# A change to a kernel

A Trainium2 kernel in raw Bass. Each change is traced through the code before it is run; then its result is given, and at the end why.

## The inputs

From the reference program:

~~~python
D_MODEL = 1024
BATCH = 1
SEQ = 1024
DEPTH = 2
CTX_LEN = 256
GRID_W = 64
SWA_HEADS = 4
SWA_KV_HEADS = 2
SWA_HEAD_DIM = 64
SWA_WINDOW = 128
SWA_BLOCK = 128
DN_HEADS = 4
DN_HEAD_DIM = 64
DN_CONV = 5
DN_CHUNK = 64
RET_HEADS = 4
RET_QK_DIM = 32
RET_V_DIM = 64
RET_CHUNK = 64
MLA_HEADS = 4
MLA_Q_RANK = 256
MLA_KV_RANK = 128
MLA_NOPE_DIM = 64
MLA_ROPE_DIM = 32
MLA_V_DIM = 64
MLA_BLOCK = 128
D_FF = 4 * D_MODEL
ROPE_BASE = 10000.0
NORM_EPS = 1e-6
LN_EPS = 1e-5
DEEPNORM_ALPHA = (2 * DEPTH) ** 0.25
DEEPNORM_BETA = (8 * DEPTH) ** -0.25
SWA_Q = SWA_HEADS * SWA_HEAD_DIM
SWA_KV = SWA_KV_HEADS * SWA_HEAD_DIM
DN_W = DN_HEADS * DN_HEAD_DIM
RET_QK = RET_HEADS * RET_QK_DIM
RET_V = RET_HEADS * RET_V_DIM
MLA_OUT = MLA_HEADS * MLA_V_DIM
MIX_WIDTH = SWA_Q + DN_W + RET_V + MLA_OUT
IN_SPLITS = (SWA_Q, SWA_KV, SWA_KV, 3 * DN_W, DN_W, 4 * DN_HEADS, RET_QK, RET_QK, RET_V, RET_V,
             MLA_Q_RANK, MLA_KV_RANK, MLA_ROPE_DIM)
IN_WIDTH = sum(IN_SPLITS)
~~~

The reference program's inputs, by name, type and shape:

~~~text
x: float32 [1, 1024, 1024]
c: float32 [1, 1024]
ctx: float32 [1, 256, 1024]
c_ctx: float32 [1024]
ada_w: float32 [2, 1024, 6144]
ada_b: float32 [2, 6144]
w_in: float32 [2, 1024, 2736]
swa_sink: float32 [2, 4]
dn_conv_w: float32 [2, 5, 768]
dn_a_log: float32 [2, 2, 4]
dn_dt_bias: float32 [2, 2, 4]
dn_norm_g: float32 [2, 64]
ret_log1m_gamma: float32 [2, 2, 4]
ret_norm_g: float32 [2, 256]
mla_q_norm: float32 [2, 256]
mla_w_uq: float32 [2, 256, 384]
mla_kv_norm: float32 [2, 128]
mla_w_ukv: float32 [2, 128, 512]
w_out: float32 [2, 1024, 1024]
ln1_g: float32 [2, 1024]
ln1_b: float32 [2, 1024]
w_ff1: float32 [2, 1024, 4096]
w_ff2: float32 [2, 4096, 1024]
ln2_g: float32 [2, 1024]
ln2_b: float32 [2, 1024]
~~~

## The kernel

This version passes the check below. Parts that the changes do not touch are left out, as marked.

~~~python
from contextlib import ExitStack, contextmanager
import numpy as np
import concourse.bass as bass
from concourse import mybir
ALU = mybir.AluOpType
ACT = mybir.ActivationFunctionType
AX = mybir.AxisListType
F32 = mybir.dt.float32
F32R = mybir.dt.float32r
P = 128
DM = 1024
KT = DM // P
NCTX, NLAT = 256, 1024
NTOK = NCTX + NLAT
NT = NTOK // P
# ... lines 16 to 18 left out
H = 4
# ... lines 20 to 30 left out
PREP_HALVES, OUT_HALVES = 11, 4
# ... lines 32 to 35 left out
HALF_AT = [n for n, kind in enumerate(STREAM) if kind == "half"]
# ... lines 37 to 42 left out
def chunk_params():
    at, out = 0, {}
# ... lines 45 to 106 left out
def spread(ap, axis, n):
    shape = list(ap.shape)
    shape.insert(axis, n)
    return ap.unsqueeze(axis).broadcast_to(shape)
class Lane:
    def __init__(self, eng, name, sems, book):
        self.e, self.name, self.sems, self.book = eng, name, sems, book
        self.seen, self.at = {}, {}
        self.i, self.times, self.loops, self.n, self.base, self.phase = None, 1, 0, 0, 0, 0
    def nth(self, name, k=1, per=0):
        v = self.seen.get(name, 0) + k
        return v + self.i * per if per and self.i is not None else v
    def passed(self, name, n):
        self.seen[name] = self.seen.get(name, 0) + n
    def tally(self, name, n=1):
        key = (self.phase, name)
        self.book["new"][key] = self.book["new"].get(key, 0) + n * self.times
        return n
    def link(self, ins):
        self.n += 1
        ins.then_inc(self.sems["chain_" + self.name], 1)
        v = self.base + self.n
        if self.i is not None:
            v = v + self.i * self.book["links"].get((self.name, self.loops), 1)
        self.e.wait_ge(self.sems["chain_" + self.name], v)
# ... lines 132 to 150 left out
    def barrier(self):
# ... lines 152 to 158 left out
        self.seen = dict(self.at)
SEM_NAMES = [
# ... lines 161 to 163 left out
    "prod", "evac_act", "evac_dve", "relu", "sq_done", "ln_mean", "ln_centred", "ln_square", "ln_var", "ln_root",
    "ln_sum", "ln_moved", "out_free", "ln_scaled", "fold", "h_seg", "x_seg",
    "z_mm", "z_sb", "ss", "rstd", "normed", "cT_mm", "cT_sb", "up_mm", "up_v", "qk_roped", "qkT_mm", "qkT_sb",
    "exped", "weighed", "y_done", "scores", "rowmax", "probs", "pT_mm", "pT_act", "pv", "yT_mm", "yT_sb",
    "tables", "s_norm", "s_y", "s_sink",
# ... lines 169 to 177 stand in the diff
    with ExitStack() as ctx:
        sb = lambda name, shape: ctx.enter_context(nc.sbuf_tensor(name, shape, F32))
        ps = ctx.enter_context(nc.psum_tensor("ps", [P, 8, 512], F32))
        sems = {n: ctx.enter_context(nc.semaphore(n)) for n in SEM_NAMES}
        cshape = {"ident": 128, "tri": 256, "upto": 256, "ones": 128, "rel": 256, "age": 256,
                  "left": 2, "heads_diag": 256, "pick": 2, "rope": NT * 128}
        consts = sb("consts", [P, sum(cshape.values())])
        cst, at = {}, 0
# ... lines 186 to 188 left out
        ident, ones = cst["ident"], cst["ones"]
        two = lambda n_: cst[n_].rearrange("p (a b) -> p a b", a=2)
        tri, upto, rel, age = (two(n_) for n_ in ("tri", "upto", "rel", "age"))
# ... lines 192 to 198 left out
        small = sb("small", [P, 168])
        shapes = {"Xn": [P, KT * NTOK], "Hn": [P, KT * NTOK], "Yn": [P, KT * NTOK], "ring": [P, 2, KT * CW], "temp": [P, 10448]}
        with ExitStack() as once:
            Xn, Hn, Yn, ring, temp = (once.enter_context(nc.sbuf_tensor(n, s_, F32)) for n, s_ in shapes.items())
        Xn_r, Hn_r, Yn_r, ring_r, temp_r = (ctx.enter_context(nc.sbuf_tensor(n + "_parts", s_, F32R)) for n, s_ in shapes.items())
# ... lines 204 to 208 left out
        def cut(region, base, *shape):
            n = int(np.prod(shape))
            ap = region[:, base:base + n]
            if len(shape) == 2:
                ap = ap.rearrange("p (a b) -> p a b", a=shape[0])
            if len(shape) == 3:
                ap = ap.rearrange("p (a b c) -> p a b c", a=shape[0], b=shape[1])
            return ap, base + n
        SH1, SC1, G1, SH2, SC2, G2 = (8 * j for j in range(6))
        ss = small[:, 0:8]
        rs = small[:, 8:16]
        nsink = small[:, 32:36]
        rowneg, den, rden = (small[:, 64 + 8 * j:72 + 8 * j] for j in range(3))
        lg_ret = small[:, 36:44]
        lg_row = small[:, 44:46]
# ... lines 224 to 231 stand in the diff
        musum = small[:, 128:132]
        m_z, a0 = cut(temp, 0, 2, 256)
        m_qk, a1 = cut(temp, a0, 2, H * 96)
        m_cT, a2 = cut(temp, a1, 2, 256)
# ... lines 236 to 248 left out
        m_k, b0 = cut(Yn, 0, H, NTOK)
        m_v, b1 = cut(Yn, b0, NT, 256)
# ... lines 251 to 259 left out
        for _ in range(3):
# ... lines 261 to 284 left out
        r_qs, _ = cut(temp, 0, 2, 2, P)
# ... lines 286 to 292 left out
        PADDED = NTOK + 8
        raw, i0 = cut(temp, 0, 6, PADDED)
        d_z, i1 = cut(temp, i0, NT, 256)
        d_ab, i2 = cut(temp, i1, NT, 16)
        assert i1 == AB_AT and i2 <= 10448
# ... lines 298 to 305 stand in the diff
        cv_y, _ = cut(Yn, 2 * NTOK, PADDED - 4)
        ringf = ring[:].rearrange("p a b -> p (a b)")
        n_sq, l1 = cut(ringf, 0, 4, NTOK)
        n_sel = ringf[:, l1:l1 + 641]
        n_gather, l2 = cut(ringf, l1, 4, 32)
        n_widen, l2 = cut(ringf, l2, 4, P)
# ... lines 312 to 318 stand in the diff
            for n_ in ("lower", "upper", "step", "first"):
                b[n_], r0_ = cut(ringf, r0_, H, 64)
            for n_ in ("at", "qkd", "inv"):
                b[n_] = []
                for _ in range(2):
                    half_, r0_ = cut(ringf, r0_, H, P)
                    b[n_].append(half_)
# ... lines 326 to 339 stand in the diff
        H_lo, _ = cut(Hn_r, 0, KT, NTOK)
        G_hi, _ = cut(Xn_r, 0, KT, NTOK)
        Y_lo, _ = cut(Yn_r, 0, KT, NTOK)
        U = Y[:, 0:FW // P, :]
# ... lines 344 to 349 left out
        ln_r, _ = cut(temp, 2048, 3, 512)
        squares, _ = cut(temp, 0, KT, NTOK)
# ... lines 352 to 371 left out
        def gate_buffers(region):
            out, at_ = {}, 0
# ... lines 374 to 389 left out
        def swa_plan(L):
# ... lines 391 to 396 left out
            first = {}
# ... lines 398 to 400 left out
            plan = [(what, n_, 0) for n_ in range(3) for what in ("scores", "soft")]
# ... lines 402 to 431 left out
        def latent_chunks(units):
            chunks = [(n_, k, min(k + 4, latent_keys(t))) for n_, (t, h) in enumerate(units) for k in range(0, latent_keys(t), 4)]
            first = [[c[0] for c in chunks].index(n_) for n_ in range(len(units))] + [len(chunks)]
            return chunks, first
        def latent_ada(L):
            at_ = {}
            for c in range(len(ADA_WITH[L])):
                for step, what in enumerate((("rows", 2 * c), ("rows", 2 * c + 1), ("cond", c))):
                    at_[5 * c + 2 + step if c else (-2, -1, 1)[step]] = what
            return at_
        def latent_users(L):
            units = latent_units(L)
            chunks, first = latent_chunks(units)
            at_, users = latent_ada(L), []
            for n_ in range(-2, len(units)):
                mine = [("turn", c) for c in range(first[n_], first[n_ + 1])] if n_ >= 0 else []
                users += mine[:2] + ([at_[n_]] if n_ in at_ else []) + mine[2:]
# ... lines 449 to 454 stand in the diff
        def scan_plan():
            both = lambda what, s_, lv=0: [(what, s_, 0, lv), (what, s_, 1, lv)]
            one = lambda what, s_, q: [(what, s_, q, 0)]
# ... lines 458 to 464 stand in the diff
                then = lambda what, q: one(what, s_ + 2, q) if s_ + 2 < NT else []
# ... lines 466 to 474 stand in the diff
            return plan
        block = ctx.enter_context(nc.Block())
        def start(lane):
            for n_, k_ in CREDITS[lane.name].items():
# ... lines 479 to 510 left out
        def _(sp):
# ... lines 512 to 531 left out
            for L in range(DEPTH):
                mine = HALF_AT[(PREP_HALVES + OUT_HALVES) * L:(PREP_HALVES + OUT_HALVES) * (L + 1)]
                first = 0 if L == 0 else HALF_AT[PREP_HALVES + OUT_HALVES]
# ... lines 535 to 550 left out
                            sp.dma_start(d["kept"][:, ks, lo - NCTX:hi - NCTX], X[:, ks, lo:hi]).then_inc(sems[f"x_part_{2 * c + b}"], 16)
# ... lines 552 to 559 left out
                    sp.dma_start(X[:, :, NCTX:NTOK], d["kept"]).then_inc(sems["x_back"], 16)
# ... lines 561 to 583 left out
        def _(pe):
# ... lines 585 to 636 left out
            def ada_turn(bank):
                pe.wait_ge(sems["ada_kept"], state["rows"])
                for s_ in range(2):
                    kept = chunk_at(state["chunk"] - 2 + s_)[:, 0:512]
# ... lines 641 to 689 left out
                        pe.wait_ge(sems["qkT_sb"], nth("qkT_sb", y - 1))
# ... lines 691 to 767 left out
            def swa_attention(L):
                units, chunks, first, plan = swa_plan(L)
                group = [slice(0, 64), slice(64, 128)]
                flat = [ps[:, 2 * g:2 * g + 2, :].rearrange("p a b -> p (a b)") for g in range(2)]
                for what, n_, ci in plan:
                    t, j = units[n_]
                    keys, side = swa_keys(t)
                    if what == "scores":
                        if n_:
                            pe.wait_ge(sems["rowmax"], nth("rowmax", 2 * n_))
                        at_ = 0
# ... lines 779 to 818 left out
                            pe.wait_ge(sems["qkT_sb"], nth("qkT_sb", v - 1))
# ... lines 820 to 822 left out
            def retention():
                for i in range(3 * NT + 3):
# ... lines 825 to 839 left out
                            pe.wait_ge(sems["qkT_sb"], nth("qkT_sb", v))
# ... lines 841 to 858 left out
                    if 0 <= s_ < NT:
                        t = ret_order[s_]
                        if s_ == 0:
                            pe.wait_ge(sems["qkT_sb"], nth("qkT_sb", NT))
                        else:
                            pe.wait_ge(sems["probs"], nth("probs", s_))
                        for h in range(H):
                            rows = slice(32 * h, 32 * h + 32)
# ... lines 867 to 917 left out
            def dn_norm():
                def turns(base, first_bank, pairs_):
                    for c in pairs_:
                        if base == 2 and c == 0:
                            pe.wait_ge(sems["d_norm"], nth("d_norm", 8))
                        if c >= 2:
                            pe.wait_ge(sems["qkT_sb"], nth("qkT_sb", c - 1 + (NT // 2 if base == 2 else 0)))
# ... lines 925 to 928 left out
                def widen(x_):
                    for s_ in range(4):
                        rows = slice(32 * s_, 32 * s_ + 32)
# ... lines 932 to 938 left out
                for x_, j in enumerate(NORM_ORDER):
# ... lines 940 to 943 left out
                    for s_, (lo, hi) in enumerate(norm_segments):
                        m = pe.matmul(ps[32 * s_:32 * s_ + 32, 0, 0:320], n_gather[:, j, :], n_sq[:, j, lo:hi], start=(x_ == 0), stop=(x_ == 3),
                                      skip_group_check=True)
                m.then_inc(sems["d_sum"], tally("d_sum"))
                turns(4, 4, (4,))
                pe.wait_ge(sems["rstd"], nth("rstd", 1))
                widen(0)
                widen(1)
# ... lines 952 to 957 stand in the diff
                for what, s_, q, lv in scan_plan():
                    b, now, tile = sc[q], s_ % 2, scan_tiles[s_][q]
                    at_, inv, cols = b["at"][now], b["inv"][now], slice(tile * P, (tile + 1) * P)
                    pair, prod, tail = ps[:, q, :], ps[:, 2 + q, :], ps[:, 4 + q, :]
                    upper = b["first"] if lv == 1 else b["upper"]
# ... lines 963 to 986 stand in the diff
                        if s_:
                            pe.wait_ge(sems[f"u_lower{q}"], nth(f"u_lower{q}", 6 * s_))
                            pe.wait_ge(sems[f"u_upper{q}"], nth(f"u_upper{q}", 5 * s_))
                        for h in range(H):
# ... lines 991 to 1000 stand in the diff
                            pe.wait_ge(sems[f"u_full{q}"], nth(f"u_full{q}", s_))
                        pe.wait_ge(sems[f"u_lower{q}"], nth(f"u_lower{q}", 6 * s_ + lv))
                        for h in range(H):
                            for r in blocks:
                                m = pe.matmul(prod[r, of(h)], at_[r, h, r], b["lower"][r, h, :], start=True, stop=True, skip_group_check=True)
                        m.then_inc(sems[f"u_ymm{q}"], tally(f"u_ymm{q}"))
                    if what == "u":
                        pe.wait_ge(sems[f"u_ysb{q}"], nth(f"u_ysb{q}", 5 * s_ + lv))
                        if lv > 1:
                            pe.wait_ge(sems[f"u_upper{q}"], nth(f"u_upper{q}", 5 * s_ + lv - 1))
# ... lines 1011 to 1017 left out
                        m.then_inc(sems[f"u_umm{q}"], tally(f"u_umm{q}"))
                    if what == "x":
                        for q_ in range(2):
                            pe.wait_ge(sems[f"u_lower{q_}"], nth(f"u_lower{q_}", 6 * s_ + 6))
                        for h in range(H):
                            for q_ in range(2):
# ... lines 1024 to 1026 left out
                                if h == H - 1:
                                    m.then_inc(sems[f"u_xmm{q_}"], tally(f"u_xmm{q_}"))
                    if what == "z":
                        for q_ in range(2):
                            pe.wait_ge(sems[f"u_xsb{q_}"], nth(f"u_xsb{q_}", s_ + 1))
                            pe.wait_ge(sems[f"u_upper{q_}"], nth(f"u_upper{q_}", 5 * s_ + 5))
# ... lines 1033 to 1248 left out
        def _(act):
# ... lines 1250 to 1254 left out
            def flat(ap):
                return ap.rearrange("p a b -> p (a b)")
# ... lines 1257 to 1333 left out
                        .then_inc(sems["qkT_sb"], tally("qkT_sb"))
            def swa_attention(L):
                units, chunks, first, plan = swa_plan(L)
                for what, n_, ci in plan:
                    t, j = units[n_]
                    n_k = len(swa_keys(t)[0])
                    if what == "soft":
                        pair = swa_pair(n_)
                        for g in range(2):
                            at_ = slice(pair.start + g, pair.start + g + 1)
# ... lines 1344 to 1356 left out
            def latent_attention(L):
                units = latent_units(L)
                chunks, first = latent_chunks(units)
                n_units, ada_at, users = len(units), latent_ada(L), latent_users(L)
                def exps(n_):
# ... lines 1362 to 1364 left out
                    at_ = slice(n_ % 8, n_ % 8 + 1)
# ... lines 1366 to 1370 left out
                def turned(c):
                    _, k0, k1 = chunks[c]
                    act.wait_ge(sems["pT_mm"], nth("pT_mm", c + 1))
                    A(m_pT[:, k0:k1, :], ps[:, users[("turn", c)][0], 0:(k1 - k0) * P].rearrange("p (a b) -> p a b", b=P), ACT.Copy)\
                        .then_inc(sems["pT_act"], tally("pT_act"))
# ... lines 1376 to 1407 left out
                        m.then_inc(sems["qkT_sb"], tally("qkT_sb"))
# ... lines 1409 to 1415 left out
                    act.wait_ge(sems["sk"], nth("sk", 1))
# ... lines 1417 to 1446 left out
                        A(r_qkT[:, 1, tile_cols(v)], ps[:, 2, P:2 * P], ACT.Copy).then_inc(sems["qkT_sb"], tally("qkT_sb"))
# ... lines 1448 to 1459 left out
            def dn_project():
# ... lines 1461 to 1479 left out
                for t in range(NT):
# ... lines 1481 to 1483 left out
                    A(d_z[:, t, :], ps[:, 4 + t % 2, 0:256], ACT.Copy).then_inc(sems["z_sb"], tally("z_sb"))
                ln.passed("c_y", 6)
                ln.passed("z_mm", NT)
            def dn_norm():
                ab = d_ab.rearrange("p t (q a h) -> p t q a h", q=2, a=2)
                def turned(c):
                    act.wait_ge(sems["qkT_mm"], nth("qkT_mm", c + 1))
                    if c < NT // 2:
                        out, bank, scale = kv_tok[:, 2 * c:2 * c + 2, 256:512], 4 + c % 2, 0.5
                    else:
                        c -= NT // 2
                        out, bank, scale = kv_tok[:, 2 * c:2 * c + 2, 0:256], 6 + c % 2, 1.0
                    A(out, ps[:, bank, :].rearrange("p (t c) -> p t c", t=2), ACT.Copy, scale=scale).then_inc(sems["qkT_sb"], tally("qkT_sb"))
                for j in (2, 3):
                    A(n_sq[:, j, :], raw[:, j, 0:NTOK], ACT.Square).then_inc(sems["sq_done"], tally("sq_done"))
# ... lines 1499 to 1501 left out
                A(nega, par["a_log"], ACT.Exp)
                ln.link(A(flat(d_w), flat(d_w), ACT.Exp))
                for q in range(2):
                    m = A(d_bt[:, :, 4 * q:4 * q + 4], ab[:, :, q, 1, :], ACT.Tanh, scale=0.5)
                m.then_inc(sems["dn_gates2"], tally("dn_gates2"))
                act.wait_ge(sems["d_sum"], nth("d_sum", 1))
                A(n_root, ps[:, 0, 0:320], ACT.Sqrt, bias=n_eps, scale=1.0).then_inc(sems["d_root"], tally("d_root"))
                for c in range(2, NT // 2):
# ... lines 1510 to 1524 stand in the diff
                        if what == "seed" and s_:
                            act.wait_ge(sems[f"u_xmm{q}"], nth(f"u_xmm{q}", s_))
                        A(flat(b["lower"]), ps[:, q, 0:256], ACT.Copy).then_inc(sems[f"u_lower{q}"], tally(f"u_lower{q}"))
                        if lv in (1, 2, 3, 4):
                            A(flat(b["upper"]), ps[:, q, 256:512], ACT.Copy).then_inc(sems[f"u_upper{q}"], tally(f"u_upper{q}"))
                        if lv == 5:
                            if s_ >= 2:
                                act.wait_ge(sems[f"u_vmm{q}"], nth(f"u_vmm{q}", s_ - 1))
                            for r in blocks:
                                m = A(b["inv"][s_ % 2][r, :, r], ps[r, q, 256:512].rearrange("p (h c) -> p h c", h=H), ACT.Copy)
                            m.then_inc(sems[f"u_upper{q}"], tally(f"u_upper{q}"))
                    if what == "x":
                        for q_ in range(2):
                            off = blocks[1 - q_]
                            act.wait_ge(sems[f"u_xmm{q_}"], nth(f"u_xmm{q_}", s_ + 1))
                            A(flat(sc[q_]["step"])[off], ps[off, 2 + q_, 0:256], ACT.Copy, scale=-1.0).then_inc(sems[f"u_xsb{q_}"], tally(f"u_xsb{q_}"))
# ... lines 1541 to 1546 left out
                    if what == "w":
                        act.wait_ge(sems[f"u_wmm{q}"], nth(f"u_wmm{q}", s_ + 1))
                        A(b["wt"], ps[:, 4 + q, 0:256], ACT.Copy, scale=-1.0).then_inc(sems[f"u_wsb{q}"], tally(f"u_wsb{q}"))
            def gate(g_, L):
# ... lines 1551 to 1555 left out
                A(flat(g_["th"]), flat(g_["z"]), ACT.Tanh, scale=0.5).then_inc(sems["g_tanh"], tally("g_tanh"))
# ... lines 1557 to 1732 left out
        def _(dve):
# ... lines 1734 to 1737 left out
            TT, TS, STT = dve.tensor_tensor, dve.tensor_scalar, dve.scalar_tensor_tensor
            def flat(ap):
                return ap.rearrange("p a b -> p (a b)")
# ... lines 1741 to 1842 left out
            def swa_attention(L):
                units, chunks, first, plan = swa_plan(L)
                flat_ = [ps[:, 2 * g:2 * g + 2, :].rearrange("p a b -> p (a b)") for g in range(2)]
                for what, n_, ci in plan:
                    t, j = units[n_]
                    keys, side = swa_keys(t)
                    n_k, pair = len(keys), swa_pair(n_)
                    if what == "soft":
# ... lines 1851 to 1853 left out
                        for g in range(2):
                            at_ = slice(pair.start + g, pair.start + g + 1)
# ... lines 1856 to 1868 left out
            def latent_attention(L):
                units = latent_units(L)
                n_units, ada_at, users = len(units), latent_ada(L), latent_users(L)
                def rowmax(n_):
                    t, h = units[n_]
                    base = latent_scores(n_, t)[0]
                    at_ = slice(n_ % 8, n_ % 8 + 1)
                    dve.wait_ge(sems["scores"], nth("scores", n_ + 1))
                    dve.tensor_reduce(rowneg[:, at_], m_flat[:, base:base + latent_keys(t) * P], AX.X, ALU.min).then_inc(sems["rowmax"], tally("rowmax"))
                def divide(n_):
                    t, h = units[n_]
                    at_ = slice(n_ % 8, n_ % 8 + 1)
# ... lines 1881 to 1921 left out
            def retention():
                x = lambda ap, h: ap.rearrange("p (h a c) -> p h a c", h=h, a=2)
                hd = lambda ap: ap.rearrange("p (h c) -> p h c", h=H)
# ... lines 1925 to 1929 left out
                        TS(lg_row, lg_row, -1.0, 1.0, ALU.mult, ALU.add).then_inc(sems["sk"], tally("sk"))
# ... lines 1931 to 1937 left out
                        dve.sem_inc(sems["r_ready"], tally("r_ready"))
# ... lines 1939 to 1991 left out
            def normed(n_):
                hd = lambda ap: ap.rearrange("p (h c) -> p h c", h=H)
                dve.wait_ge(sems["rstd"], nth("rstd", n_ + 1))
                link(TT(hd(r_oc[:, n_ % 2, :]), hd(r_oc[:, n_ % 2, :]), spread(rs2[:, 4 * (n_ % 2):4 * (n_ % 2) + 4], 2, 64), ALU.mult))
                STT(r_oc[:, n_ % 2, :], r_oc[:, n_ % 2, :], 0.5, r_g[:, n_, :], ALU.mult, ALU.mult).then_inc(sems["normed"], tally("normed"))
            def dn_project():
# ... lines 1998 to 2006 left out
                for j in range(6):
                    for n_ in range(3 * j, 3 * j + 3):
                        if n_ % 2:
# ... lines 2010 to 2012 left out
                            TS(raw[:, j, lo + off:hi + off], ps[:, n_ % 4, 0:hi - lo], 1.0, None, ALU.mult).then_inc(sems["evac_dve"], tally("evac_dve"))
# ... lines 2014 to 2019 left out
                    for k in range(5):
                        src = raw[:, j, k:k + width]
                        w_ = taps[:, j, k:k + 1]
                        m = TS(cv_y, src, w_, None, ALU.mult) if k == 0 else STT(cv_y, src, w_, cv_y, ALU.mult, ALU.add)
                        link(m)
                    dve.sem_inc(sems["c_y"], tally("c_y"))
                silu(5)
                ln.passed("prod", 18)
# ... lines 2028 to 2033 stand in the diff
                link(TS(flat(d_w), flat(d_x), -1.0, None, ALU.mult))
                link(TT(flat(d_w), flat(d_w), flat(d_x), ALU.min))
                dve.sem_inc(sems["dn_gates"], tally("dn_gates"))
                for j in (0, 1):
                    TT(n_sq[:, j, :], raw[:, j, 0:NTOK], raw[:, j, 0:NTOK], ALU.mult).then_inc(sems["d_sq"], tally("d_sq"))
                TS(flat(d_x), flat(d_x), 0.0, None, ALU.max)
                dve.wait_ge(sems["dn_gates2"], nth("dn_gates2", 1))
                TS(flat(d_bt), flat(d_bt), 1.0, 0.5, ALU.add, ALU.mult)
                TS(flat(d_w), flat(d_w), 1.0, None, ALU.add).then_inc(sems["dn_gates"], tally("dn_gates"))
# ... lines 2043 to 2045 left out
                for x_, j in enumerate(NORM_ORDER):
                    for s_, (lo, hi) in enumerate(norm_segments):
                        dve.wait_ge(sems["d_wide"], nth("d_wide", n_ + 1))
                        TT(raw[:, j, lo:hi], raw[:, j, lo:hi], ps[:, s_, 0:320], ALU.mult).then_inc(sems["d_norm"], tally("d_norm"))
                        n_ += 1
# ... lines 2051 to 2076 stand in the diff
                        dve.wait_ge(sems[f"u_dt{q}"], nth(f"u_dt{q}", s_ + 1))
                        if s_ >= 2:
# ... lines 2079 to 2093 stand in the diff
                        dve.wait_ge(sems[f"u_kept{q}"], nth(f"u_kept{q}", s_ + 1))
                        for e in range(2):
                            rows = slice(64 * e, 64 * e + 64)
                            TT(b["S"][rows, :, rows], b["kept"].rearrange("p (j c) -> p j c", j=2)[rows, :, rows], tail[rows, 0:P].rearrange("p (j c) -> p j c", j=2), ALU.add)
                        link(TT(flat(b["o"]), tail[:, 256:512], flat(b["o"]), ALU.add))
                        link(TT(d_o[:, tile, :], d_o[:, tile, :], flat(b["o"]), ALU.add))
                        dve.sem_inc(sems[f"u_done{q}"], tally(f"u_done{q}"))
            def gate(g_):
                heads, th = (lambda ap, n: ap.rearrange("p (h c) -> p h c", h=n)), flat(g_["th"])
# ... lines 2103 to 2107 left out
                TS(g_["root"], g_["root"], 1.0 / 64, EPS, ALU.mult, ALU.add).then_inc(sems["g_veps"], tally("g_veps"))
# ... lines 2109 to 2121 left out
            def add_gated(L, n_, bank, cols, gate_):
                add_block(L, bank, n_ // len(cols), *cols[n_ % len(cols)], gate_).then_inc(sems["evac_dve"], tally("evac_dve"))
# ... lines 2124 to 2336 left out
        def _(pool):
# ... lines 2338 to 2340 left out
            TT, TS, COPY = pool.tensor_tensor, pool.tensor_scalar, pool.tensor_copy
# ... lines 2342 to 2378 left out
            def retention():
                hd = lambda ap: ap.rearrange("p a (h c) -> p a h c", h=H)
                pool.wait_ge(sems["tables"], nth("tables", 2))
                for t in range(NT):
                    pool.wait_ge(sems["qk_roped"], nth("qk_roped", t + 1))
                    TT(hd(r_kzs[:, :, tile_cols(t)]), hd(spread(r_k[:, t, :], 1, 2)), spread(zeta, 3, 32), ALU.mult).then_inc(sems["r_kz"], tally("r_kz"))
                pool.wait_ge(sems["r_ready"], nth("r_ready", 1))
                pool.wait_ge(sems["qkT_sb"], nth("qkT_sb", NT))
                for s_ in range(NT + 1):
                    if s_ < NT:
                        if s_ >= 2:
                            pool.wait_ge(sems["pv"], nth("pv", s_ - 1))
                        TT(r_qs[:, s_ % 2, :, :], spread(r_qkT[:, 0, tile_cols(ret_order[s_])], 1, 2), r_xi, ALU.mult).then_inc(sems["r_stage"], tally("r_stage"))
# ... lines 2392 to 2396 left out
            def swa_mask():
                link(pool.memset(s_mask[:, P:4 * P], 0.0))
                COPY(s_mask[:, 0:P], upto[:, 0, :])
                COPY(s_mask[:, 4 * P:5 * P], upto[:, 1, :])
            def swa_attention(L):
                units, chunks, first, plan = swa_plan(L)
                for what, n_, ci in plan:
                    if what == "soft":
                        t, j = units[n_]
                        n_k = len(swa_keys(t)[0])
                        if n_ >= 3:
                            pool.wait_ge(sems["pT_mm"], nth("pT_mm", first[n_ - 2]))
# ... lines 2409 to 2417 stand in the diff
                for q in range(2):
                    pool.memset(sc[q]["S"], 0.0)
# ... lines 2420 to 2428 stand in the diff
                for full in sc[0]["inv"]:
# ... lines 2430 to 2438 stand in the diff
                            pool.wait_ge(sems[f"u_umm{q}"], nth(f"u_umm{q}", 6 * s_ - 4))
                        for r in (slice(0, 64), slice(64, P)):
# ... lines 2441 to 2460 stand in the diff
                    link(TT(by(half_hi[s]), by(half[s]), spread(ones, 1, HALF // P), ALU.mult))
                    TT(half_lo[s], half[s], half_hi[s].bitcast(F32), ALU.subtract).then_inc(sems["split"], tally("split"))
                cols = tokens(L)
                for s in (ready_first(L), 1 - ready_first(L)):
# ... lines 2465 to 2468 left out
                for c, (lo, hi) in enumerate(cols):
# ... lines 2470 to 2543 left out
def pack_params(w, L):
    rows = lambda a: np.broadcast_to(np.ravel(a)[None, :], (P, np.size(a)))
# ... lines 2546 to 2560 left out
def kernel(**inputs):
# ... lines 2562 to 2581 left out
    def program(book):
        nc = _bacc.Bacc("TRN2", target_bir_lowering=False, num_devices=1)
        d = {k: nc.dram_tensor("in_" + k, v.shape, F32, kind="ExternalInput").ap() for k, v in arrays.items()}
        d["kept"] = nc.dram_tensor("kept_x", (P, KT, NLAT), F32, kind="Internal").ap()
# ... lines 2586 to 2595 left out
~~~

## The check

Each version is built for the chip and then run in the instruction-level simulator with its race detector on. The run must end, and the outputs must be finite and agree with the reference within bounds. A version can fail by a data race, a semaphore race, a deadlock, NaN or inf, wrong values, a read of memory that it has not written, or a refusal by the build. The simulator fills memory that was never written with NaN and refuses most reads of bytes that still belong to an earlier tile. The race detector takes semaphore waits and drains, with what follows from them, as order. Queue order serves between TensorE's matmuls and transposes, except in the row-tile case below; on another engine it does not order a compute instruction's write after an earlier compute instruction's read, whatever the distance. It also counts as data races, when nothing orders them, two engines on one PSUM bank and 32-partition quadrant, reads included; two matmuls from different row tiles of one tiling mode into one bank and quadrant; and two Pool instructions in which different Q7 cores both read or both write the same 16 partitions, the cores being counted from each operand's start partition. A wait on an engine's compute instruction covers its earlier compute instructions. Most reads of SBUF or PSUM bytes last written under another tensor's name are refused, padding included.

## Change 1, to the kernel above

~~~diff
--- before.py
+++ after.py
@@ -169,9 +169,9 @@
     "r_kz", "r_kv", "r_state", "r_stage", "r_o",
     "g_tanh", "g_veps", "g_rstd", "g_y",
     "c_y", "sel_in", "d_wide", "dn_ready", "d_sq", "d_sum", "d_root", "d_norm", "dn_gates",
-    "dn_gates2", "r_ready", "sk",
+    "dn_gates2", "dn_gate_mm", "dn_gate_sb", "r_ready", "sk",
 ] + [f"{n}{d}" for d in range(2) for n in (
-    "u_stage", "u_g", "u_arg", "u_dt", "u_gram", "u_first", "u_ymm", "u_ysb", "u_umm", "u_lower", "u_upper", "u_xmm", "u_xsb",
+    "u_g", "u_arg", "u_dt", "u_gram", "u_first", "u_ymm", "u_ysb", "u_umm", "u_lower", "u_upper", "u_xmm", "u_xsb",
     "u_zmm", "u_full", "u_keg", "u_wmm", "u_wsb", "u_vmm", "u_vsb", "u_omm", "u_done", "u_at", "u_kt", "u_kept")]
 CREDITS = {"pe": {}, "dve": {}, "act": {}, "pool": {}}
 def build(nc, d, book):
@@ -224,8 +224,6 @@
         zeta = small[:, 46:54].rearrange("p (a b) -> p a b", a=2)
         gch = small[:, 54:56]
         nega = small[:, 56:64]
-        gc = [small[:, 64 + 8 * j:72 + 8 * j] for j in range(2)]
-        tl = [small[:, 104 + 12 * j:116 + 12 * j] for j in range(2)]
         ss2 = small[:, 136:144]
         rs2 = small[:, 144:152]
         mhalf = small[:, 160:168]
@@ -298,8 +296,11 @@
         d_o = temp[:, 4 * PADDED:4 * PADDED + NT * 256].rearrange("p (t c) -> p t c", t=NT)
         kv_tok, j0 = cut(Hn, 0, NT, 512)
         levels, j1 = cut(Hn, j0, 2, SCAN_MASKS, 64)
-        d_lg, j5 = cut(Hn, j1 + PADDED - 4, NT, 8)
-        d_bt, j6 = cut(Hn, j5, NT, 8)
+        d_lg, gap = cut(Hn, j1, H, 32)
+        g_row, gap = cut(Hn, gap, 2, P)
+        g_tok, gap = cut(Hn, gap, H, 32)
+        g_exp, gap = cut(Hn, gap, 3, P)
+        d_bt, j6 = cut(Hn, j1 + PADDED - 4, NT, 8)
         d_x, j7 = cut(Hn, j6, NT, 8)
         d_w, j8 = cut(Hn, j7, NT, 8)
         norm_segments = [(320 * s_, 320 * s_ + 320) for s_ in range(4)]
@@ -312,7 +313,7 @@
         n_eps, l3 = cut(ringf, l2, 1)
         n_root, l4 = cut(ringf, l3, 320)
         assert l4 <= 2 * KT * CW
-        sc, y0, r0_, gap = [], 2 * NTOK, 0, j1
+        sc, y0, r0_ = [], 2 * NTOK, 0
         spare = j8
         for q_ in range(2):
             b = {}
@@ -326,14 +327,9 @@
             for n_ in ("keg", "kt", "wt", "vn"):
                 b[n_], y0 = cut(Yn, y0, 256)
             b["o"], y0 = cut(Yn, y0, H, 64)
-            b["gm"], gap = cut(Hn, gap, H, P)
             b["ex"], spare = cut(Hn, spare, H, P)
             b["S"], spare = cut(Hn, spare, 2, P)
             b["kept"], spare = cut(Hn, spare, 256)
-            b["egt"] = []
-            for _ in range(3):
-                e_, spare = cut(Hn, spare, 12)
-                b["egt"].append(e_)
             sc.append(b)
         assert y0 <= 4 * NTOK and r0_ <= 8192 and gap <= j1 + PADDED - 4 and spare <= KT * NTOK
         H_hi, _ = cut(temp_r, 0, KT, NTOK)
@@ -449,6 +445,10 @@
             return {of: (5 + i % 2, users[i - 2] if i >= 2 else None) for i, of in enumerate(users)}
         def rows_ahead(L):
             return 4 + 2 * sum(len(calls) for calls in ADA_WITH[:L])
+        def gate_col(q, t):
+            return 16 * q + t
+        def gate_exp(kind, q, t):
+            return g_exp[:, kind, :].rearrange("p (h n) -> p h n", h=H)[:, :, gate_col(q, t)]
         scan_tiles = [(s_, CT - 1 - s_) for s_ in range(CT)] + [(CT + s_, NT - 1 - s_) for s_ in range(NT - CT)]
         def scan_banks(s_, q):
             return (4, 5) if (s_, q) == (0, 1) else (6, 7)
@@ -458,7 +458,7 @@
             plan = []
             for what in ("gsum", "arg", "exp", "gram", "at", "first"):
                 plan += both(what, 0)
-            plan += both("gm", 1) + one("gsum", 1, 0) + both("seed", 0)
+            plan += one("gsum", 1, 0) + both("seed", 0)
             for s_ in range(NT):
                 late = lambda what, q: one(what, s_ - 1, q) if s_ else []
                 soon = lambda what, q: one(what, s_ + 1, q) if s_ + 1 < NT else []
@@ -466,9 +466,9 @@
                 y, u = (lambda lv, w_=w_: both(w_, s_, lv) for w_ in "yu")
                 plan += late("w", 0) + y(1) + late("w", 1) + late("kept", 0) + late("kept", 1) + soon("arg", 0)
                 plan += late("v", 0) + soon("exp", 0) + u(1) + y(2) + late("o", 0) + both("keg", s_) + soon("gram", 0)
-                plan += u(2) + late("out", 0) + soon("at", 0) + late("v", 1) + then("gm", 0) + y(3) + soon("gsum", 1)
+                plan += u(2) + late("out", 0) + soon("at", 0) + late("v", 1) + y(3) + soon("gsum", 1)
                 plan += u(3) + soon("first", 0) + soon("arg", 1) + y(4) + soon("exp", 1) + late("o", 1) + soon("gram", 1)
-                plan += u(4) + late("out", 1) + soon("at", 1) + then("gm", 1) + y(5) + soon("first", 1) + u(5) + both("kt", s_)
+                plan += u(4) + late("out", 1) + soon("at", 1) + y(5) + soon("first", 1) + u(5) + both("kt", s_)
                 plan += then("gsum", 0) + soon("seed", 0) + [("x", s_, 0, 0)] + soon("seed", 1) + [("z", s_, 0, 0)]
             for what in ("w", "kept", "v", "o", "out"):
                 plan += both(what, NT - 1)
@@ -952,6 +952,15 @@
                 widen(2)
                 turns(2, 6, range(2))
                 widen(3)
+                pe.wait_ge(sems["dn_ready"], nth("dn_ready", 1))
+                pe.wait_ge(sems["qkT_sb"], nth("qkT_sb", 4))
+                lg = d_lg.rearrange("p h n -> p (h n)")
+                for q in range(2):
+                    pe.matmul(ps[:, 5, 64 * q:64 * q + 64], tri[:, q, :], d_lg[:, :, 16 * q:16 * q + 16], start=True, stop=True, skip_group_check=True)
+                pe.matmul(ps[:, 5, P:2 * P], ones, lg, start=True, stop=True, skip_group_check=True)
+                for q in range(2):
+                    m = pe.matmul(ps[:, 5, (2 + q) * P:(3 + q) * P], lg, tri[:, q, :], start=True, stop=True, skip_group_check=True)
+                m.then_inc(sems["dn_gate_mm"], tally("dn_gate_mm"))
                 turns(2, 6, range(2, NT // 2))
             def dn_scan():
                 blocks = [slice(0, 64), slice(64, P)]
@@ -963,24 +972,22 @@
                     of = lambda h: slice(h * 64, (h + 1) * 64)
                     if what == "gsum":
                         if s_:
-                            pe.wait_ge(sems[f"u_stage{q}"], nth(f"u_stage{q}", s_))
-                        if s_:
                             pe.wait_ge(sems[f"u_at{1 - q}"], nth(f"u_at{1 - q}", s_ + q))
                         if (s_, q) == (1, 0):
                             pe.wait_ge(sems["u_at0"], nth("u_at0", 1))
                         b0, b1 = scan_banks(s_, q)
-                        pe.matmul(ps[:, b0, :], ones, b["gm"].rearrange("p a b -> p (a b)"), start=True, stop=True)
-                        lg = d_lg[:, tile, 4 * q:4 * q + 4]
-                        pe.matmul(ps[:, b1, 0:4], tri[:, q, :], lg, start=True, stop=True)
-                        pe.matmul(ps[:, b1, 4:8], ones, lg, start=True, stop=True).then_inc(sems[f"u_g{q}"], tally(f"u_g{q}"))
+                        for e in range(2):
+                            for g, bank in enumerate((b0, b1)):
+                                rows, at_row = blocks[g], 32 * (2 * g + e) + gate_col(q, tile)
+                                m = pe.matmul(ps[:, bank, e * P:(e + 1) * P], ident[rows, at_row:at_row + 1].broadcast_to([64, P]), g_row[rows, q, :],
+                                              start=True, stop=True, skip_group_check=True)
+                        m.then_inc(sems[f"u_g{q}"], tally(f"u_g{q}"))
                     if what == "gram":
                         pe.wait_ge(sems[f"u_arg{q}"], nth(f"u_arg{q}", s_ + 1))
                         for h in range(H):
                             rows = slice(64 * (h % 2), 64 * (h % 2) + 64)
-                            kk = raw[rows, 2 + h // 2, cols]
                             out = ps[:, scan_banks(s_, q)[h % 2], :].rearrange("p (a j c) -> p a j c", a=2, j=2)[:, :, h // 2, :]
-                            pe.matmul(out[:, 0, :], kk, kk, start=True, stop=True)
-                            m = pe.matmul(out[:, 1, :], kk, raw[rows, h // 2, cols], start=True, stop=True)
+                            m = pe.matmul(out, raw[rows, 2 + h // 2, cols], raw[rows, h // 2:h // 2 + 3:2, cols], start=True, stop=True)
                         m.then_inc(sems[f"u_gram{q}"], tally(f"u_gram{q}"))
                     if what == "seed":
                         pe.wait_ge(sems[f"u_first{q}"], nth(f"u_first{q}", s_ + 1))
@@ -991,10 +998,9 @@
                             for r in blocks:
                                 pe.matmul(pair[r, h * 64:(h + 1) * 64], b["first"][r, h, :], ident[r, r],
                                           start=(h == 0), stop=False, skip_group_check=True)
-                        for h in range(H):
-                            for r in blocks:
-                                m = pe.matmul(pair[r, 256 + h * 64:320 + h * 64], ident[r, r], b["first"][r, h, :],
-                                              start=False, stop=False, skip_group_check=True)
+                        for r in blocks:
+                            m = pe.matmul(pair[r, 256:512], ident[r, r], b["first"][r].rearrange("p h c -> p (h c)"),
+                                          start=False, stop=False, skip_group_check=True)
                         m.then_inc(sems[f"u_umm{q}"], tally(f"u_umm{q}"))
                     if what == "y":
                         if lv == 1 and s_:
@@ -1510,15 +1516,20 @@
                     turned(c)
                 act.wait_ge(sems["dn_gates"], nth("dn_gates", 2))
                 A(flat(d_w), flat(d_w), ACT.Ln).then_inc(sems["dn_gates2"], tally("dn_gates2"))
-                for c in range(NT // 2, NT):
+                for c in range(NT // 2, NT - 1):
                     turned(c)
+                act.wait_ge(sems["dn_gate_mm"], nth("dn_gate_mm", 1))
+                A(flat(g_row), ps[:, 5, 2 * P:4 * P], ACT.Copy)
+                A(g_exp[:, 2, :], ps[:, 5, P:2 * P], ACT.Exp)
+                act.wait_ge(sems["dn_gate_sb"], nth("dn_gate_sb", 1))
+                A(g_exp[:, 0:2, :], g_exp[:, 0:2, :], ACT.Exp)
+                turned(NT - 1)
             def dn_scan():
                 blocks = [slice(0, 64), slice(64, P)]
                 for what, s_, q, lv in scan_plan():
                     b = sc[q]
                     if what == "exp":
                         act.wait_ge(sems[f"u_arg{q}"], nth(f"u_arg{q}", s_ + 1))
-                        A(b["egt"][s_ % 3], tl[q], ACT.Exp)
                         A(flat(b["ex"]), flat(b["ex"]), ACT.Exp).then_inc(sems[f"u_dt{q}"], tally(f"u_dt{q}"))
                     if what in ("seed", "u"):
                         act.wait_ge(sems[f"u_umm{q}"], nth(f"u_umm{q}", 6 * s_ + lv + 1))
@@ -2028,6 +2039,7 @@
                 ln.passed("g_tanh", 6)
             def dn_norm():
                 ab = d_ab.rearrange("p t (q a h) -> p t q a h", q=2, a=2)
+                link(dve.memset(d_lg, 0.0))
                 for q in range(2):
                     m = TT(d_x[:, :, 4 * q:4 * q + 4], ab[:, :, q, 0, :], spread(par["dt"][:, 4 * q:4 * q + 4], 1, NT), ALU.add)
                 link(m)
@@ -2051,26 +2063,33 @@
                     if x_ == 1:
                         dve.wait_ge(sems["dn_gates2"], nth("dn_gates2", 2))
                         link(TT(flat(d_x), flat(d_x), flat(d_w), ALU.add))
-                        STT(d_lg, d_x, -1.0, spread(nega, 1, NT), ALU.mult, ALU.mult).then_inc(sems["dn_ready"], tally("dn_ready"))
+                        for q in range(2):
+                            cols = slice(4 * q, 4 * q + 4)
+                            m = STT(d_lg[:, :, 16 * q:16 * q + NT].rearrange("p h t -> p t h"), d_x[:, :, cols], -1.0, spread(nega[:, cols], 1, NT),
+                                    ALU.mult, ALU.mult)
+                        m.then_inc(sems["dn_ready"], tally("dn_ready"))
+                dve.wait_ge(sems["dn_gate_mm"], nth("dn_gate_mm", 1))
+                sums = ps[:, 5, 0:P].rearrange("p (q h t) -> p h q t", q=2, h=H)
+                link(TS(g_tok.rearrange("p h (q t) -> p h q t", q=2), sums, 1.0, None, ALU.mult))
+                TS(g_exp[:, 0, :], flat(g_tok), 1.0, None, ALU.mult)
+                TT(g_exp[:, 1, :], ps[:, 5, P:2 * P], flat(g_tok), ALU.subtract).then_inc(sems["dn_gate_sb"], tally("dn_gate_sb"))
             def dn_scan():
                 hd = lambda ap: ap.rearrange("p (h c) -> p h c", h=H)
                 grams = [ps[:, n_:n_ + 2, :].rearrange("p e (a j c) -> p e a j c", a=2, j=2) for n_ in (4, 6)]
                 by_half = lambda ap: ap.rearrange("p (j e) c -> p e j c", e=2)
                 for what, s_, q, lv in scan_plan():
                     b, now, tile = sc[q], s_ % 2, scan_tiles[s_][q]
-                    at_, eg, tail = b["at"][now], b["egt"][s_ % 3], ps[:, 4 + q, :]
+                    at_, eg, tail = b["at"][now], gate_exp(0, q, tile), ps[:, 4 + q, :]
                     b0, b1 = scan_banks(s_, q)
                     gram = grams[(b0 - 4) // 2]
                     if what == "arg":
                         dve.wait_ge(sems[f"u_g{q}"], nth(f"u_g{q}", s_ + 1))
                         if s_:
                             dve.wait_ge(sems[f"u_dt{q}"], nth(f"u_dt{q}", s_))
-                        link(TS(gc[q], ps[:, b1, 0:8], 1.0, None, ALU.mult))
-                        TS(tl[q][:, 0:4], gc[q][:, 0:4], 1.0, None, ALU.mult)
-                        TT(tl[q][:, 4:8], gc[q][:, 4:8], gc[q][:, 0:4], ALU.subtract)
-                        TS(tl[q][:, 8:12], gc[q][:, 4:8], 1.0, None, ALU.mult)
                         for h in range(H):
-                            m = STT(b["ex"][:, h, :], hd(ps[:, b0, :])[:, h, :], gc[q][:, h:h + 1], upto[:, q, :], ALU.subtract, ALU.min)
+                            rows_ = ps[:, (b0, b1)[h // 2], (h % 2) * P:(h % 2 + 1) * P]
+                            at_col = gate_col(q, tile)
+                            m = STT(b["ex"][:, h, :], rows_, g_tok[:, h, at_col:at_col + 1], upto[:, q, :], ALU.subtract, ALU.min)
                         m.then_inc(sems[f"u_arg{q}"], tally(f"u_arg{q}"))
                     if what == "at":
                         dve.wait_ge(sems[f"u_gram{q}"], nth(f"u_gram{q}", s_ + 1))
@@ -2079,15 +2098,15 @@
                             dve.wait_ge(sems[f"u_omm{q}"], nth(f"u_omm{q}", s_ - 1))
                             dve.wait_ge(sems[f"u_xmm{q}"], nth(f"u_xmm{q}", s_ - 1))
                         for h in range(H):
-                            STT(at_[:, h, :], gram[:, h % 2, 0, h // 2, :], d_bt[:, tile, 4 * q + h:4 * q + h + 1], b["ex"][:, h, :],
+                            STT(at_[:, h, :], gram[:, h % 2, 1, h // 2, :], d_bt[:, tile, 4 * q + h:4 * q + h + 1], b["ex"][:, h, :],
                                 ALU.mult, ALU.mult)
-                        TT(by_half(b["qkd"][now]), gram[:, :, 1, :, :], by_half(b["ex"]), ALU.mult).then_inc(sems[f"u_at{q}"], tally(f"u_at{q}"))
+                        TT(by_half(b["qkd"][now]), gram[:, :, 0, :, :], by_half(b["ex"]), ALU.mult).then_inc(sems[f"u_at{q}"], tally(f"u_at{q}"))
                     if what == "y":
                         dve.wait_ge(sems[f"u_ymm{q}"], nth(f"u_ymm{q}", 5 * s_ + lv))
                         TT(b["step"], hd(ps[:, 2 + q, 0:256]), spread(levels[:, q, lv, :], 1, H), ALU.mult).then_inc(sems[f"u_ysb{q}"], tally(f"u_ysb{q}"))
                     if what == "v":
                         dve.wait_ge(sems[f"u_vmm{q}"], nth(f"u_vmm{q}", s_ + 1))
-                        TT(b["o"], hd(tail[:, 0:256]), spread(eg[:, 0:4], 2, 64), ALU.mult)
+                        TT(b["o"], hd(tail[:, 0:256]), spread(eg, 2, 64), ALU.mult)
                         TT(hd(b["vn"]), hd(tail[:, 256:512]), spread(d_bt[:, tile, 4 * q:4 * q + 4], 2, 64), ALU.mult).then_inc(sems[f"u_vsb{q}"], tally(f"u_vsb{q}"))
                     if what == "out":
                         dve.wait_ge(sems[f"u_omm{q}"], nth(f"u_omm{q}", s_ + 1))
@@ -2409,9 +2428,6 @@
                         COPY(s_p[n_ % 3][:, :, n_k * P], nsink[:, 2 * j:2 * j + 2]).then_inc(sems["s_sink"], tally("s_sink"))
             def off_diagonal(q):
                 return (slice(64, P), slice(0, 64)) if q == 0 else (slice(0, 64), slice(64, P))
-            def gates_of(s_, q):
-                tile = scan_tiles[s_][q]
-                return TT(sc[q]["gm"], spread(tri[:, q, :], 1, H), spread(d_lg[:, tile, 4 * q:4 * q + 4], 2, P), ALU.mult)
             def dn_stage():
                 pool.wait_ge(sems["qkT_mm"], nth("qkT_mm", NT // 2))
                 pool.memset(d_o[:], 0.0)
@@ -2420,9 +2436,6 @@
                 rows, cols = off_diagonal(1)
                 for full in sc[1]["inv"]:
                     pool.memset(full[rows, :, cols], 0.0)
-                pool.wait_ge(sems["dn_ready"], nth("dn_ready", 1))
-                for q in range(2):
-                    gates_of(0, q)
             def dn_scan():
                 hd = lambda ap: ap.rearrange("p (h c) -> p h c", h=H)
                 rows, cols = off_diagonal(0)
@@ -2430,9 +2443,6 @@
                     link(pool.memset(full[rows, :, cols], 0.0))
                 for what, s_, q, lv in scan_plan():
                     b, now, tile = sc[q], s_ % 2, scan_tiles[s_][q]
-                    if what == "gm":
-                        pool.wait_ge(sems[f"u_g{q}"], nth(f"u_g{q}", s_))
-                        gates_of(s_, q).then_inc(sems[f"u_stage{q}"], tally(f"u_stage{q}"))
                     if what == "first":
                         pool.wait_ge(sems[f"u_at{q}"], nth(f"u_at{q}", s_ + 1))
                         if s_:
@@ -2441,20 +2451,17 @@
                             link(TT(b["first"][r], b["at"][now][r, :, r], spread(levels[r, q, 0, :], 1, H), ALU.mult))
                         TT(b["first"], b["first"], spread(levels[:, q, 6, :], 1, H), ALU.add).then_inc(sems[f"u_first{q}"], tally(f"u_first{q}"))
                     if what == "kept":
-                        pool.wait_ge(sems[f"u_dt{q}"], nth(f"u_dt{q}", s_ + 1))
                         if s_:
                             pool.wait_ge(sems[f"u_done{q}"], nth(f"u_done{q}", s_))
-                        TT(hd(b["kept"]), hd(b["S"].rearrange("p a b -> p (a b)")), spread(b["egt"][s_ % 3][:, 8:12], 2, 64), ALU.mult)                            .then_inc(sems[f"u_kept{q}"], tally(f"u_kept{q}"))
+                        TT(hd(b["kept"]), hd(b["S"].rearrange("p a b -> p (a b)")), spread(gate_exp(2, q, tile), 2, 64), ALU.mult)                            .then_inc(sems[f"u_kept{q}"], tally(f"u_kept{q}"))
                     if what == "keg":
-                        pool.wait_ge(sems[f"u_dt{q}"], nth(f"u_dt{q}", s_ + 1))
                         if s_:
                             pool.wait_ge(sems[f"u_wmm{q}"], nth(f"u_wmm{q}", s_))
-                        TT(hd(b["keg"]), hd(kv_tok[:, tile, 0:256]), spread(b["egt"][s_ % 3][:, 0:4], 2, 64), ALU.mult).then_inc(sems[f"u_keg{q}"], tally(f"u_keg{q}"))
+                        TT(hd(b["keg"]), hd(kv_tok[:, tile, 0:256]), spread(gate_exp(0, q, tile), 2, 64), ALU.mult).then_inc(sems[f"u_keg{q}"], tally(f"u_keg{q}"))
                     if what == "kt":
-                        pool.wait_ge(sems[f"u_dt{q}"], nth(f"u_dt{q}", s_ + 1))
                         if s_:
                             pool.wait_ge(sems[f"u_omm{q}"], nth(f"u_omm{q}", s_))
-                        TT(hd(b["kt"]), hd(kv_tok[:, tile, 0:256]), spread(b["egt"][s_ % 3][:, 4:8], 2, 64), ALU.mult).then_inc(sems[f"u_kt{q}"], tally(f"u_kt{q}"))
+                        TT(hd(b["kt"]), hd(kv_tok[:, tile, 0:256]), spread(gate_exp(1, q, tile), 2, 64), ALU.mult).then_inc(sems[f"u_kt{q}"], tally(f"u_kt{q}"))
             def mlp(L):
                 def split(s):
                     by = lambda ap: ap.rearrange("p (a b) -> p a b", b=P)
~~~

### Trace

1. The hunks, in order.
 - Semaphores: `dn_gate_mm` and `dn_gate_sb` added; `u_stage` dropped.
 - `small`: `gc` and `tl` dropped.
 - Hn: `d_lg` becomes [4,32] at j1, with `g_row` [2,128], `g_tok` [4,32] and `g_exp` [3,128] after it; `d_bt` moves to j1+PADDED-4; `gm` and `egt` go.
 - Helpers `gate_col` and `gate_exp`; the `gm` entries leave the plan.
 - PE `dn_norm`: five matmuls into bank 5.
 - PE `dn_scan`: `gsum` through one-hot weights, `gram` with one matmul per head, `seed` with a wide second half.
 - ACT `dn_norm`: evacuation of bank 5 and two Exp. ACT `exp` loses `egt`.
 - DVE `dn_norm`: memset of `d_lg`, new layout, reads of bank 5. DVE `arg`, `at` and `v` re-indexed.
 - Pool: `gates_of` and the `u_dt` waits removed; `kept`, `keg` and `kt` read `g_exp`.

2. Space and layout. The gap is PADDED-4 = 1284 elements. The new buffers take 128+256+128+384 = 896, so `gap <= j1 + PADDED - 4` holds. `spare` starts 80 elements lower than before and loses `egt`. Columns are h*32 + 16q + t with t at most 9, so q=0 uses 0..9 and q=1 uses 16..25. The others are zero by the linked `dve.memset(d_lg, 0.0)`, so `ones` and `tri` products read no unwritten column. What last used the gap, and whether `silu(5)` reads it just before the memset, stands in left-out lines.

3. Values of the gate matmuls. `tri[:, q, :]` against `d_lg[:, :, 16q:16q+16]` gives 64 columns in (h, t) order at 64q. The view `"p (q h t) -> p h q t"` has q=2, h=4, t=16, and lands in `g_tok` as h*32+16q+t. The product of `lg` with `tri[:, q, :]` puts the prefix row of column n on partition n. The bank's column ranges are 0..127, 128..255, 256..383 and 384..511. Each matmul has start=True: it clears bits and not data, and none accumulates. Values are sound.

4. Waits before bank 5 is written. Turns c=0..4 of the v half use banks 4+c%2, so bank 5 was last read by ACT `turned(3)`. `pe.wait_ge(sems["qkT_sb"], nth("qkT_sb", 4))` covers c=0..3. Later turns use banks 6 and 7, and the widen outputs read by DVE are banks 0..3. `dn_ready` covers `d_lg`. The write side is ordered.

5. Can these waits form a cycle? `dn_ready` comes in DVE's x_=1 trip, which needs the second `dn_gates2`; ACT gives that before turns 5 onward. PE has issued widen 0 and 1 by then. Turn c=4 of the k half waits for `qkT_sb` 3+5 = 8, and ACT has done turns 0..8 before it blocks on `dn_gate_sb`. DVE reaches `dn_gate_sb` after the 16 `d_wide` segments, all issued by PE before the gate matmuls. No cycle appears.

6. Who reads bank 5 afterwards? PE's last gate matmul increments `dn_gate_mm` once. ACT runs:
 `act.wait_ge(sems["dn_gate_mm"], nth("dn_gate_mm", 1))`
 `A(flat(g_row), ps[:, 5, 2 * P:4 * P], ACT.Copy)`
 `A(g_exp[:, 2, :], ps[:, 5, P:2 * P], ACT.Exp)`
 DVE runs:
 `dve.wait_ge(sems["dn_gate_mm"], nth("dn_gate_mm", 1))`
 then the linked TS from `ps[:, 5, 0:P]`, and `TT(g_exp[:, 1, :], ps[:, 5, P:2 * P], flat(g_tok), ALU.subtract)`.
 Both sides touch all 128 partitions of bank 5, hence all four quadrants. Does anything order them?
 - ACT waits for `dn_gate_sb` only after both of its bank reads, so that wait does not put DVE's reads first.
 - DVE waits on nothing from ACT after `dn_gates2` 2, which ACT raised before turns 5..8. Its chain waits concern itself alone.
 - ACT's preceding `turned(8)` waits for `qkT_mm` 9, which PE raises after the gate matmuls. The printed condition on that turn is `qkT_sb`; `d_norm` 8 is waited for on the earlier c=0 turn of the k half. `d_norm` 8 is DVE's second x_ trip, well before DVE's bank 5 reads. Lines 925-928 are left out, but they precede the gate reads' own signal, and the only signal DVE gives after reading bank 5 is `dn_gate_sb`, a new name.
 So the two pairs of reads are unordered in both directions. The Trainium skill's PSUM page says that two different engines on one bank and quadrant collide, reads against reads included, even on disjoint columns. The check counts this too.

7. `gsum`. For q=1, t=9, g=1, e=1, `at_row` is 32*3+25 = 121, inside rows 64..127 and holding head 3. Head h lies in bank `(b0, b1)[h // 2]` at column (h%2)*128, as `arg` reads it. Row tile 0 writes b0 only and row tile 64 writes b1 only; `gram` keeps the same split by h%2. No two row tiles share a bank here.

8. `gram` slices: h//2=0 takes raw 0 and 2; h//2=1 takes 1 and 3. Plane a=0 is then q against k, and a=1 is k against k. `at` reads a=1 for `at_` and a=0 for `qkd`. Consistent. `seed`'s wide matmul covers 256 contiguous columns of `first[r]`, in the quadrants whose bits the h=0 matmul cleared, so it overwrites as before.

9. Does removing `u_stage` and the `u_dt` waits uncover a reuse? `arg(s,0)` rewrites `ex`, read by `at(s-1,0)`. Its `u_g0` follows a PE wait on `u_at1` of s, a later DVE instruction than that read. `arg(s,1)` follows `u_at0` of s+1, later than `at(s-1,1)`. `kept` waits for `u_done`, `keg` for `u_wmm` and `kt` for `u_omm`; these cover the rewritten buffers from s=1. The first reads of `g_row` and `g_exp` in the scan depend on ordering between `dn_norm` and `dn_scan` that stands in left-out lines.

10. Weighing. Values, space and liveness hold in the printed code. The certain fault is bank 5: ACT and DVE both leave `dn_gate_mm` and read the same bank and quadrants with no order between them, and this is met in `dn_norm`, before the scan. The gap's earlier user is unseen and weighs little. The forecast is a data race reported as a PSUM bank conflict between ACT and DVE.

Verdict before the run: it fails with a data race (chance of passing: 5 in 100).

### Result

The version failed with a data race.

~~~text
PsumBankConflict: PSUM bank conflict (core 0): Activation READ(ps) and the earlier DVE READ(ps) both use PSUM bank 5, partitions 0-31, and nothing orders them: the earlier instruction is DVE instruction #910 and engine Activation is only synchronized with DVE instructions through #903.
Prior Instruction I-28596 : DVE TensorTensor out=[dt.float32@Hn_set+6656:[[10240, 128], [1, 128]]] in=[dt.float32@ps_set+2688:[[4096, 128], [1, 128]], dt.float32@Hn_set+6400:[[10240, 128], [1, 128]]] op=AluOpType.subtract  update:S[dn_gate_sb]++1
Current Instruction I-24062 : ACT Activation wait:S[dn_gate_mm]>=1 out=[dt.float32@Hn_set+6144:[[10240, 128], [1, 256]]] in=[dt.float32@ps_set+2816:[[4096, 128], [1, 256]], 0, 1, 0] func=ActivationFunctionType.Copy 
~~~

## Trying a fix

Step 6 found it: DVE #910, the subtract, reads `ps_set+2688` (bank 5 from column 128); the Activation Copy reads `ps_set+2816` (from column 256), synchronized only through DVE #903. Taking the `dn_gate_sb` wait before both ACT bank reads supplies the missing order.

~~~diff
--- before.py
+++ after.py
@@ -1520,7 +1520,7 @@
                     turned(c)
                 act.wait_ge(sems["dn_gate_mm"], nth("dn_gate_mm", 1))
+                act.wait_ge(sems["dn_gate_sb"], nth("dn_gate_sb", 1))
                 A(flat(g_row), ps[:, 5, 2 * P:4 * P], ACT.Copy)
                 A(g_exp[:, 2, :], ps[:, 5, P:2 * P], ACT.Exp)
-                act.wait_ge(sems["dn_gate_sb"], nth("dn_gate_sb", 1))
                 A(g_exp[:, 0:2, :], g_exp[:, 0:2, :], ACT.Exp)
                 turned(NT - 1)
~~~

DVE signals `dn_gate_sb` on its last bank 5 read, so both ACT reads now follow both DVE reads. No count changes. DVE needs nothing from ACT after `dn_gates2`, so no cycle appears, and `turned(NT - 1)` still closes the ACT work. The remaining risk is a second fault in the scan, where `u_stage` and the `u_dt` waits went and the first use of `g_row` likely rests on left-out waits. Chance of passing: 77 in 100.

The patched version passed the check.

The run confirms that one moved wait clears the reported race and lets the whole check pass; the patched version was not run on a chip. The patch cures the fault and gives up the overlap of ACT's bank 5 reads with DVE's; the kept `dn_gate_mm` wait on ACT is now redundant. "its last bank 5 read" and "DVE needs nothing from ACT after `dn_gates2`" hold in `dn_norm` only: in `dn_scan` DVE reads `ps[:, 4 + q, :]` and waits for `u_dt`.

## Why change 1 failed

The deciding rule is on the Trainium skill's PSUM page, and the check applies it too: two engines may not be on one bank and 32-partition quadrant at once, whatever columns they read or write. Before the change the gate sums went to the scan's banks and DVE alone read them; ACT took `tl[q]` from SBUF after `u_arg`.

A chip would be harmed when the reads overlap. The page measured ScalarE-read with VectorE-read collisions on 20/20 executes, with error 1004 and mostly wrong data; this kernel on a chip is not run.

The trace in hindsight. Step 6 decided it and named the reported pair.
 One phrase there is false: "the only signal DVE gives after reading bank 5 is `dn_gate_sb`". The first reader is wrapped in `link`, which also raises DVE's chain semaphore. In the printed code `link` makes only DVE itself wait on it, so the finding stands.
 The recounts hold: 896 of 1284 elements, `qkT_sb` 8, ACT turns 0 to 8, `at_row` 121.
 Steps 2 and 9 left doubts on omitted lines: the gap's earlier user and the order from `dn_norm` into `dn_scan`. The failing run alone did not settle the second. The patched version leaves the lines of both as the change wrote them and passes, which clears both in the simulator.

To carry over. When a change packs several results into one PSUM bank and lets ACT and DVE evacuate them after the same matmul semaphore, check that a wait orders each read by one engine against each read by the other in the same 32-partition quadrant, whatever the columns.
